# A change to a kernel

A Trainium2 kernel in Tile for eight cores. Each change is traced through the code before it is run; then its result is given, and at the end why.

## The inputs

From the reference program:

~~~python
D_MODEL = 1024
BATCH = 1
SEQ = 512
DEPTH = 1
GRID_W = 64
MIX_WIDTH = D_MODEL
NA_HEADS = 8
NA_WIDTH = MIX_WIDTH // 2
NA_HEAD_DIM = NA_WIDTH // NA_HEADS
NA_WIN_ROWS = 8
NA_WIN_COLS = 16
HG_HEADS = 4
HG_WIDTH = MIX_WIDTH // 4
HG_VAL_DIM = HG_WIDTH // HG_HEADS
HG_KEY_DIM = 64
HG_KWIDTH = HG_HEADS * HG_KEY_DIM
HG_CHUNK = 64
MEM_TOKENS = 256
MEM_HEADS = 4
MEM_WIDTH = MIX_WIDTH // 4
MEM_HEAD_DIM = MEM_WIDTH // MEM_HEADS
IN_SPLITS = (NA_WIDTH, NA_WIDTH, NA_WIDTH,
             HG_KWIDTH, HG_KWIDTH, HG_KWIDTH,
             HG_WIDTH, HG_WIDTH,
             MEM_WIDTH)
IN_WIDTH = sum(IN_SPLITS)
PEER_HEADS = 8
PEER_NKEYS = 128
PEER_TOPK = 16
PEER_QDIM = 256
N_EXPERTS = PEER_NKEYS * PEER_NKEYS
PEER_BLOCK = 128
RMS_EPS = 1e-6
kernel_name = 'hybrid_natten_hgrn2_memxattn_peer_encoder'
_drawn_inputs = setup_float32
def setup_float32(seed: int = 0) -> dict:
    key = jax.random.key(0)
    ks = jax.random.split(key, 16)
    nrm = lambda k, shape, scale: jax.random.normal(k, shape, jnp.float32) * scale
    return {
        'x': nrm(ks[0], (BATCH, SEQ, D_MODEL), 1.0),
        'mem': nrm(ks[1], (BATCH, MEM_TOKENS, D_MODEL), 1.0),
        'attn_norm_g': 1.0 + nrm(ks[2], (DEPTH, D_MODEL), 0.02),
        'w_in': nrm(ks[3], (DEPTH, D_MODEL, IN_WIDTH), D_MODEL ** -0.5),
        'na_rpb': nrm(ks[4], (DEPTH, NA_HEADS, 2 * NA_WIN_ROWS - 1, 2 * NA_WIN_COLS - 1), 0.1),
        'hg_lower_bound': nrm(ks[5], (2, DEPTH + 1, HG_KWIDTH), 0.1),
        'hg_out_norm_g': 1.0 + nrm(ks[6], (DEPTH, HG_WIDTH), 0.02),
        'mem_norm_g': 1.0 + nrm(ks[7], (DEPTH, D_MODEL), 0.02),
        'w_mem_kv': nrm(ks[8], (DEPTH, D_MODEL, 2 * MEM_WIDTH), D_MODEL ** -0.5),
        'w_out': nrm(ks[9], (DEPTH, MIX_WIDTH, D_MODEL), MIX_WIDTH ** -0.5),
        'ffn_norm_g': 1.0 + nrm(ks[10], (DEPTH, D_MODEL), 0.02),
        'peer_w_query': nrm(ks[11], (DEPTH, D_MODEL, PEER_HEADS * PEER_QDIM), D_MODEL ** -0.5),
        'peer_sub_keys': nrm(ks[12], (DEPTH, PEER_HEADS, 2, PEER_NKEYS, PEER_QDIM // 2), (PEER_QDIM // 2) ** -0.5),
        'peer_u': nrm(ks[13], (DEPTH, N_EXPERTS, D_MODEL), D_MODEL ** -0.5),
        'peer_v': nrm(ks[14], (DEPTH, N_EXPERTS, D_MODEL), 0.5),
        'final_norm_g': 1.0 + nrm(ks[15], (D_MODEL,), 0.02),
    }
def setup_float32(seed=0):
    import zlib
    import numpy as np
    out = dict(_drawn_inputs(seed))
    spreads = {}
    factors = {'hg_out_norm_g': 13.135,
     'mem_norm_g': 5.814,
     'final_norm_g': 8.187,
     'na_rpb': 6.743,
     'ffn_norm_g': 3.519}
    for name, (base, spread) in spreads.items():
        noise = np.random.default_rng([zlib.crc32(name.encode()), seed]).standard_normal(out[name].shape)
        drawn = base * np.exp(spread * noise) if base else spread * noise
        out[name] = __import__('jax').numpy.asarray(drawn.astype(out[name].dtype))
    for name, factor in factors.items():
        out[name] = (out[name] * factor).astype(out[name].dtype)
    return out
def setup_inputs():
    return {k: jnp.asarray(v).astype(jnp.bfloat16) for k, v in setup_float32(0).items()}
~~~

## The kernel

This version passes the check below. Parts that the changes do not touch are left out, as marked.

~~~python
import heapq
import ml_dtypes
import numpy as np
import concourse.bass as bass
from concourse import mybir
BF = mybir.dt.bfloat16
F32 = mybir.dt.float32
I32 = mybir.dt.int32
U32 = mybir.dt.uint32
U16 = mybir.dt.uint16
ALU = mybir.AluOpType
ACT = mybir.ActivationFunctionType
AX = mybir.AxisListType
GROUPS = [list(range(8))]
EPS = 1e-6
# ... lines 16 to 22 left out
C_FLIP, C_NAM, C_CAUS, C_IOTA, C_SEL, C_KEY, C_CODE, C_END = 0, 128, 192, 448, 576, 640, 896, 996
# ... lines 24 to 26 left out
def _cand_codes():
    code = []
    for a0, na, nb in CAND_ROWS:
        for a in range(a0, a0 + na):
            for b in range(nb):
                code.append(a * 16 + b)
    return np.array(code, dtype=np.int32)
def _table():
    eye = np.eye(128, dtype=np.float32)
# ... lines 36 to 38 left out
    namask = np.tile(np.where(inwin, 0.0, -30000.0)[::-1], (2, 1))
    flip = np.kron(np.eye(2), np.eye(64)[::-1])
# ... lines 41 to 44 left out
    code = np.tile(_cand_codes(), (128, 1))
    words = lambda a: np.ascontiguousarray(a).view(ml_dtypes.bfloat16)
    table = np.zeros((8, 128, C_END), dtype=ml_dtypes.bfloat16)
    for c in range(8):
        parts = [_bf(flip), _bf(namask), words(causal), _bf(iota),
                 _bf(eye[:, (c % 2) * 64:(c % 2) * 64 + 64]), words(key), words(code)]
        table[c] = np.concatenate(parts, axis=1)
    return table
def _merge(*chains):
    heap = [(t, n, c) for n, (t, c) in enumerate(chains)]
    heapq.heapify(heap)
    while heap:
        t, n, c = heapq.heappop(heap)
        dt = next(c, None)
        if dt is not None:
            heapq.heappush(heap, (t + dt, n, c))
def kernel(tc, ins, outs):
    nc = tc.nc
    out = outs[0]
# ... lines 64 to 72 stand in the diff
    both = [np.concatenate([eye_f, 0 * eye_f], axis=1), np.concatenate([0 * eye_f, eye_f[::-1]], axis=1)]
    perm_d = nc.inline_tensor(_bf(np.stack([both[c % 2] for c in range(8)])), name="c_perm")
    eye_d = nc.inline_tensor(_bf(np.eye(128)), name="c_eye")
    rpb_d = nc.dram_tensor("rpb_pad", [1, 640], BF)
    x, mem, w_in = ins["x"][0], ins["mem"][0], ins["w_in"][0]
    w_kv, w_out, w_q = ins["w_mem_kv"][0], ins["w_out"][0], ins["peer_w_query"][0]
    u_sh, v_sh = ins["peer_u"][0], ins["peer_v"][0]
    def sync_after(inst, earlier, why):
        tc.add_manual_dep(inst.ins, earlier.ins.name,
                          mybir.DependencyInfo(mybir.DependencyClass.Sync, mybir.DependencyReason.DATA), reason=why)
    A2A = "R P S F -> S P R F"
    AG = "R P F -> S P R F"
    with tc.sbuf_pool(name="const", bufs=1) as cp, \
         tc.sbuf_pool(name="big", bufs=1) as bp, \
         tc.psum_pool(name="ps", bufs=8) as pp:
# ... lines 88 to 102 stand in the diff
        tab = cp.tile([128, C_END], BF, name="tab")
        eyet = cp.tile([128, 128], BF, name="eyet")
        eye = eyet[:]
        permt = cp.tile([128, 2, 128], BF, name="permt")
        perm = permt[:]
        flip = tab[:, C_FLIP:C_FLIP + 128]
        namask = tab[:, C_NAM:C_NAM + 64]
        causal = tab[:, C_CAUS:C_CAUS + 256].bitcast(I32)
        iota = tab[:, C_IOTA:C_IOTA + 128]
        sel = tab[:, C_SEL:C_SEL + 64]
        key = tab[:, C_KEY:C_KEY + 256].bitcast(I32)
        code = tab[:, C_CODE:C_CODE + 2 * NCAND].bitcast(I32)
# ... lines 115 to 117 left out
        wo = bp.tile([128, 8, 1024], BF, name="wo")
        wq = bp.tile([128, 8, 256], BF, name="wq")
        sk = bp.tile([128, 2, 128], BF, name="sk")
        xo = bp.tile([64, 1024], BF, name="xo")
# ... lines 122 to 129 stand in the diff
            for _ in range(n):
                if utq[0] >= 32:
                    return
                e, hf = utq[0] // 2, utq[0] % 2
                utq[0] += 1
                pt = bank([128, 4, 128], BF)
                for kk_ in range(4):
                    k = hf * 4 + kk_
                    T.transpose(out=pt[:, kk_, :], in_=us[:, e, k * 128:(k + 1) * 128], identity=eye)
                (V.tensor_copy if hf and both else S.copy)(out=uT[:, hf * 4:hf * 4 + 4, e * 128:(e + 1) * 128], in_=pt[:])
# ... lines 140 to 189 stand in the diff
            wcols(448, 2816 + hh * 64)
            big = []
            def throttled(dst, src, depth=3):
                d_ = SP.dma_start(out=dst, in_=src)
                if len(big) >= depth:
                    sync_after(d_, big[-depth], "few loads in flight beside the exchanges")
                big.append(d_)
            SP.dma_start(out=xo[:], in_=x[bass.ds(pid * 64, 64), :])
            for hf in range(2):
                for q in range(2):
                    throttled(wo[hf * 64:hf * 64 + 64, q * 4:q * 4 + 4, :],
                              w_out[hf * 512 + q * 256:hf * 512 + q * 256 + 256, :].rearrange("(r p) d -> p r d", p=64))
            SP.dma_start(out=sk[:], in_=ins["peer_sub_keys"][0][bass.ds(pid, 1), :, :, :].rearrange("o c n q -> (o n) c q"))
            throttled(us[:, 0:1, :], u_sh[0:128, :].rearrange("(e p) d -> p e d", p=128))
            throttled(us[:, 1:2, :], u_sh[128:256, :].rearrange("(e p) d -> p e d", p=128))
            throttled(wq[:], w_q[:, bass.ds(pid * 256, 256)].rearrange("(k p) c -> p k c", p=128))
            for e in range(2, 16):
                throttled(us[:, e:e + 1, :], u_sh[e * 128:e * 128 + 128, :].rearrange("(e p) d -> p e d", p=128))
            junk = cp.tile([128, 1024], BF, name="junk")
# ... lines 209 to 247 stand in the diff
                pzv = bank([128, 4, 64])
                for i in range(4):
                    for k in range(8):
                        T.matmul(pzv[:, i, :], lhsT=hT[:, k, i * 128:(i + 1) * 128], rhs=wz[:, k, 0:64], start=(k == 0), stop=(k == 7))
                yield 1.4
# ... lines 253 to 262 stand in the diff
                    hf, bl = j // 2, j % 2
                    for e, b in enumerate((j, 3 - j)):
# ... lines 265 to 291 stand in the diff
                lf = wp.tile([128, 256], F32, name="lf")
# ... lines 293 to 299 stand in the diff
                bb3 = bb[:].rearrange("p (c t) -> p c t", t=32)
                yield 0.7
                dl = wp.tile([128, 8, 32], F32, name="dl")
                V.tensor_tensor(out=dl[:], in0=bb3[:, :, 31:32].to_broadcast([128, 8, 32]), in1=bb3, op=ALU.subtract)
                dec = wp.tile([128, 16], F32, name="dec")
                for vh in range(2):
                    for hf in range(2):
                        S.activation(out=dec[vh * 64:vh * 64 + 64, hf * 8:hf * 8 + 8], in_=bb3[hf * 64:hf * 64 + 64, :, 31], func=ACT.Exp)
# ... lines 308 to 337 stand in the diff
                        for vh in range(2):
                            T.matmul(pu[vh * 64:vh * 64 + 64, :, j * 4 + q], lhsT=kn[:, q, j, :], rhs=vn[:, j, vh * 32:vh * 32 + 32],
                                     start=True, stop=True, skip_group_check=True)
                S.activation(out=ek[:], in_=dd[:], func=ACT.Exp, scale=-1.0)
                S.activation(out=eq[:], in_=dd[:], func=ACT.Exp)
                yield 0.7
                kt = wp.tile([128, 256], BF, name="kt")
                V.tensor_tensor(out=kt[:], in0=kk[:], in1=ek[:], op=ALU.mult)
                for vh in range(2):
                    for hf in range(2):
                        S.activation(out=eb[vh * 64:vh * 64 + 64, hf * 256:hf * 256 + 256], in_=bb[hf * 64:hf * 64 + 64, :], func=ACT.Exp)
                yield 0.4
                sst = wp.tile([128, 32, 16], BF, name="sst")
                V.tensor_tensor_scan(out=sst[:].rearrange("p v c -> p (v c)"), data0=decx[:].rearrange("p v c -> p (v c)"),
                                     data1=pu[:].rearrange("p v c -> p (v c)"), initial=0.0, op0=ALU.mult, op1=ALU.add)
                qt = wp.tile([128, 256], BF, name="qt")
                pq2 = pqd[:].rearrange("p a b -> p (a b)")
                for hf in range(2):
                    rows = slice(hf * 64, hf * 64 + 64)
                    V.tensor_tensor(out=qt[rows, :], in0=pq2[rows, hf * 256:hf * 256 + 256], in1=eq[rows, :], op=ALU.mult)
                q2 = wp.tile([128, 512], BF, name="q2")
                V.tensor_tensor(out=q2[:], in0=pq2, in1=eb[:], op=ALU.mult)
                yield 1.6
                pas = []
                for hf in range(2):
                    rows = slice(hf * 64, hf * 64 + 64)
                    pa = bank([128, 2, 128])
                    for bl in range(2):
                        cs = slice(bl * 128, bl * 128 + 128)
                        T.matmul(pa[:, bl, :], lhsT=kt[rows, cs], rhs=qt[rows, cs], start=True, stop=True)
                    pas.append(pa)
                yield 0.8
                for hf in range(2):
                    V.copy_predicated(out=atm[:, hf * 2:hf * 2 + 2, :], mask=causal.unsqueeze(1).to_broadcast([128, 2, 128]), data=pas[hf][:])
# ... lines 372 to 374 left out
                for vh in range(2):
                    vsl = slice(vh * 32, vh * 32 + 32)
                    po = bank([128, 4, 32])
                    for j in range(4):
                        T.matmul(po[:, j, :], lhsT=atm[:, j, :], rhs=vn[:, j, vsl], start=(j == 0), stop=False, skip_group_check=True)
                    for j in range(4):
                        for q in range(4):
                            c = j * 4 + q
                            if c:
                                T.matmul(po[q * 32:q * 32 + 32, j, :], lhsT=q2[vh * 64:vh * 64 + 64, c * 32:c * 32 + 32],
                                         rhs=sst[vh * 64:vh * 64 + 64, :, c - 1], start=False, stop=True, skip_group_check=True,
                                         tile_position=(vh * 64, q * 32))
                    (V.tensor_copy if vh else S.copy)(out=osb[:, :, vsl], in_=po[:])
                yield 1.2
                pot = bank([128, 512])
                for j in range(4):
                    for e, b in enumerate((j, 3 - j)):
                        T.matmul(pot[64:128, j * 128:(j + 1) * 128], lhsT=osb[:, b, :], rhs=perm[:, e, :], start=(e == 0), stop=(e == 1),
                                 tile_position=(0, 64))
                pv2 = pot[64:128, :].rearrange("p (s t) -> p s t", s=8)
                S.copy(out=send_hg[64:128, 0:4, 0:64], in_=pv2[:, 0:4])
                V.tensor_copy(out=send_hg[64:128, 4:8, 0:64], in_=pv2[:, 4:8])
                yield 0.5
# ... lines 398 to 411 stand in the diff
                yield 0.8
            def na_tile(i):
                psx = bank([128, 512])
                j0 = 6 - 2 * i
                T.matmul(psx[:], lhsT=flip, rhs=bm2[:, j0 * 64:j0 * 64 + 512], start=True, stop=False)
                T.matmul(psx[:], lhsT=qT[:, i * 128:(i + 1) * 128], rhs=kT[:], start=False, stop=True)
                yield 1.0
                nm = rp.tile([128, 1], F32, name="nm")
                V.tensor_reduce(out=nm[:], in_=psx[:], axis=AX.X, op=ALU.max, negate=True)
                yield 0.75
                pr = rp.tile([128, 512], BF, name="pr")
                sm = rp.tile([128, 1], F32, name="sm")
                S.activation(out=pr[:], in_=psx[:], func=ACT.Exp, bias=nm[:], accum_out=sm[:])
                yield 0.8
                V.reciprocal(out=sm[:], in_=sm[:])
                ptp = bank([128, 4, 128], BF)
                for kb in range(4):
                    T.transpose(out=ptp[:, kb, :], in_=pr[:, kb * 128:(kb + 1) * 128], identity=eye)
                yield 0.6
                PTi = rp.tile([128, 4, 128], BF, name="PTi")
                (V.tensor_copy if i % 2 else S.copy)(out=PTi[:], in_=ptp[:])
                yield 0.6
                pon = bank([128, 64])
                for kb in range(4):
                    T.matmul(pon[:], lhsT=PTi[:, kb, :], rhs=zN[:, kb, 0:64], start=(kb == 0), stop=(kb == 3))
                yield 0.4
                S.activation(out=ona[:, i, :], in_=pon[:], func=ACT.Copy, scale=sm[:])
                yield 0.2
            def na_out():
                pna = bank([64, 512], BF)
                for i in range(4):
                    T.transpose(out=pna[:, i * 128:(i + 1) * 128], in_=ona[:, i, :], identity=eye)
                yield 0.4
                V.tensor_copy(out=send_na[:], in_=pna[:].rearrange("p (s t) -> p s t", s=8))
# ... lines 446 to 462 stand in the diff
                        T.transpose(out=pt[:, k, :], in_=ms[:, i, k * 128:(k + 1) * 128], identity=eye)
# ... lines 464 to 480 stand in the diff
                    rhs = hT[:, k, :].rearrange("p (s t) -> p s t", s=8)[:, :, bass.ds(par * 32, 32)]
                    T.matmul(pzd[:].rearrange("p (s t) -> p s t", s=8), lhsT=wz[:, k, 384:512], rhs=rhs, start=(k == 0), stop=(k == 7))
                yield 1.2
                mqT = wp.tile([64, 256], BF, name="mqT")
                s8 = lambda a: a.rearrange("p (s t) -> p s t", s=8)
                mine = s8(rT[:])[:, :, bass.ds(par * 32, 32)]
                V.scalar_tensor_tensor(out=s8(mqT[:]), in0=s8(pzd[64:128, :]), scalar=0.125, in1=mine[64:128], op0=ALU.mult, op1=ALU.mult)
# ... lines 488 to 494 stand in the diff
                    T.matmul(pms[:, i, :], lhsT=mqT[:, i * 128:(i + 1) * 128], rhs=mkT[:], start=True, stop=True)
                S.activation(out=sg[:], in_=sg[:], func=ACT.Exp, scale=-1.0)
                yield 0.4
                nmm = wp.tile([128, 2], F32, name="nmm")
                V.tensor_reduce(out=nmm[:], in_=pms[:], axis=AX.X, op=ALU.max, negate=True)
                yield 0.2
                S.activation(out=sg[:], in_=sg[:], func=ACT.Ln, bias=1.0)
# ... lines 502 to 504 left out
                for i in range(2):
                    S.activation(out=mp[:, i, :], in_=pms[:, i, :], func=ACT.Exp, bias=nmm[:, i:i + 1], accum_out=smm[:, i:i + 1])
                yield 0.3
                S.activation(out=sg[:], in_=sg[:], func=ACT.Exp, scale=-1.0)
                yield 0.3
                V.reciprocal(out=smm[:], in_=smm[:])
# ... lines 511 to 517 stand in the diff
                    for m in range(2):
                        T.transpose(out=pmt[:, m, i * 128:(i + 1) * 128], in_=mp[:, i, m * 128:(m + 1) * 128], identity=eye)
                yield 0.6
                mPT = wp.tile([128, 2, 256], BF, name="mPT")
                V.tensor_copy(out=mPT[:], in_=pmt[:])
# ... lines 523 to 534 stand in the diff
            skT = bp.tile([128, 2, 128], BF, name="skT")
            V.tensor_copy(out=skT[:], in_=pst[:])
        with tc.manual_schedule(), \
             tc.sbuf_pool(name="workb", bufs=1, reuse_waits="tile") as wp, \
             tc.sbuf_pool(name="rotb", bufs=2, reuse_waits="tile") as rp:
            px = bank([128, 8, 64])
            for dt in range(8):
                T.matmul(px[:, dt, :], lhsT=xo[:, dt * 128:(dt + 1) * 128], rhs=eye[0:64, 0:64], start=(dt == 0), stop=False, skip_group_check=True)
# ... lines 543 to 545 left out
            with tc.collective(replica_groups=GROUPS, shared_outs=[mixT[:], recv_hg[:]], sems=3) as cc:
                i0 = cc.remote_dma_broadcast_einops(mix_me, send_me[64:128], remote_sem=cc.sems[0], rearrange=A2A)
                i1 = cc.remote_dma_broadcast_einops(mixT[0:64], send_na[:], remote_sem=cc.sems[1], rearrange=A2A)
                i2 = cc.remote_dma_broadcast_einops(recv_hg[64:128], send_hg[64:128], remote_sem=cc.sems[2], rearrange=A2A)
# ... lines 550 to 553 left out
            R = slice(64, 128)
# ... lines 555 to 562 left out
            V.tensor_tensor(out=hgo[R], in0=rv[:, :, 0, 0:64], in1=rv[:, :, 1, 0:64], op=ALU.add)
            hsq = wp.tile([128, 256], BF, name="hsq")
            hgof = hgo[R].rearrange("p a b -> p (a b)")
            V.tensor_tensor(out=hsq[R], in0=hgof, in1=hgof, op=ALU.mult)
            phs = bank([128, 256])
            T.matmul(phs[R, :], lhsT=ones[R, 0:64], rhs=hsq[R, :], start=True, stop=True, tile_position=(64, 64))
            px_in((6, 7))
            hrs = wp.tile([128, 256], F32, name="hrs")
            rstd_of(hrs[R, :], phs[R, :], 64, rows=R)
            hg2 = wp.tile([128, 4, 64], F32, name="hg2")
            V.tensor_tensor(out=hg2[R].rearrange("p h (q t) -> p h q t", q=2), in0=rv[:, :, :, 64:96],
                            in1=hgn[R].unsqueeze(2).unsqueeze(3).to_broadcast([64, 4, 2, 32]), op=ALU.mult)
            V.tensor_tensor(out=hgo[R], in0=hgo[R], in1=hg2[R], op=ALU.mult)
            V.tensor_tensor(out=mixT[R, 0:4, :], in0=hgo[R], in1=hrs[R].rearrange("p (h t) -> p h t", h=4), op=ALU.mult)
# ... lines 577 to 579 left out
            S.activation(out=xsq[:], in_=px[:], func=ACT.Square)
            xg = wp.tile([128, 8, 64], F32, name="xg")
            V.tensor_tensor(out=xg[:], in0=px[:], in1=gff.unsqueeze(2).to_broadcast([128, 8, 64]), op=ALU.mult)
            u_transposes(1)
            pss = bank([128, 64])
            for k in range(8):
                T.matmul(pss[:], lhsT=ones[:], rhs=xsq[:, k, :], start=(k == 0), stop=(k == 7))
            r1 = wp.tile([128, 64], F32, name="r1")
            rstd_of(r1[:], pss[:], 1024)
            h2m = wp.tile([128, 8, 64], BF, name="h2m")
            V.tensor_tensor(out=h2m[:], in0=xg[:], in1=r1[:].unsqueeze(1).to_broadcast([128, 8, 64]), op=ALU.mult)
            x1T = wp.tile([128, 8, 64], F32, name="x1T")
            S.copy(out=x1T[:], in_=px[:])
# ... lines 593 to 599 left out
            def dense1(e):
# ... lines 601 to 605 left out
                d_ = SP.dma_start(out=vs[:, e:e + 1, :], in_=v_sh[e * 128:(e + 1) * 128, :].rearrange("(e p) d -> p e d", p=128))
                if e > 1:
                    sync_after(d_, gelus[e - 2], "spread the loads of v")
                gelus.append(g_)
# ... lines 610 to 614 left out
            def routing():
                qph = wp.tile([128, 2, 512], BF, name="qph")
                qpl = wp.tile([128, 2, 512], BF, name="qpl")
                for c in range(2):
# ... lines 619 to 622 left out
                    S.copy(out=qph[:, c, :], in_=pqf)
                    V.tensor_tensor(out=qpl[:, c, :], in0=pqf, in1=qph[:, c, :], op=ALU.subtract)
# ... lines 625 to 627 left out
                for i2 in range(2):
                    psc = bank([128, 4, 128])
                    for ii in range(2):
                        for c in range(2):
                            cs = slice((i2 * 2 + ii) * 128, (i2 * 2 + ii + 1) * 128)
                            T.matmul(psc[:, ii * 2 + c, :], lhsT=qph[:, c, cs], rhs=skT[:, c, :], start=True, stop=False)
                            T.matmul(psc[:, ii * 2 + c, :], lhsT=qpl[:, c, cs], rhs=skT[:, c, :], start=False, stop=True)
                    V.scalar_tensor_tensor(out=scv[:, i2 * 4:i2 * 4 + 4, :].bitcast(I32), in0=psc[:].bitcast(I32), scalar=-128,
                                           in1=key.unsqueeze(1).to_broadcast([128, 4, 128]), op0=ALU.bitwise_and, op1=ALU.bitwise_or)
                def top16(js, src, dst):
                    for j in js:
                        V.max(out=dst(j)[:, 0:8], in_=src(j))
                    for j in js:
                        V.match_replace(out=src(j), in_to_replace=dst(j)[:, 0:8], in_values=src(j), imm_value=POOL_NEG)
                    for j in js:
                        V.max(out=dst(j)[:, 8:16], in_=src(j))
# ... lines 644 to 652 left out
                for a0, na, nb in CAND_ROWS:
                    o = cand[:, :, off:off + na * nb].rearrange("p i (a b) -> p i a b", a=na)
                    V.tensor_tensor(out=o, in0=top[:, :, 0, a0:a0 + na].unsqueeze(3).to_broadcast([128, 4, na, nb]),
                                    in1=top[:, :, 1, 0:nb].unsqueeze(2).to_broadcast([128, 4, na, nb]), op=ALU.add)
                    off += na * nb
                V.scalar_tensor_tensor(out=cand[:].bitcast(I32), in0=cand[:].bitcast(I32), scalar=-256,
                                       in1=code.unsqueeze(1).to_broadcast([128, 4, NCAND]), op0=ALU.bitwise_and, op1=ALU.bitwise_or)
# ... lines 660 to 666 left out
                V.tensor_copy(out=cab[:], in_=ca[:].unsqueeze(3).to_broadcast([128, 2, 64, 2]))
                pick = wp.tile([128, 4, 3, 16], BF, name="pick")
                gx = wp.tile([128, 4, 16], F32, name="gx")
                V.tensor_tensor(out=gx[:], in0=best[:], in1=best[:, :, 0:1].to_broadcast([128, 4, 16]), op=ALU.subtract)
                yield 3.0
                S.activation(out=gx[:], in_=gx[:], func=ACT.Exp)
                gs = wp.tile([128, 4], F32, name="gs")
                ohs = [rp.tile([128, 4, 16, 16], BF, name="oh") for _ in range(2)]
                for c in range(2):
                    V.tensor_tensor(out=ohs[c][:].rearrange("p i k (a d) -> p (i k) a d", d=2), in0=cab[:, c].unsqueeze(2).to_broadcast([128, 64, 8, 2]),
                                    in1=iota[:, 0:16].rearrange("p (a d) -> p a d", d=2).unsqueeze(1).to_broadcast([128, 64, 8, 2]), op=ALU.is_equal)
                for c in range(2):
                    V.tensor_tensor(out=ohs[c][:], in0=ohs[c][:], in1=tkb[:, :, c, :].unsqueeze(2).to_broadcast([128, 4, 16, 16]), op=ALU.mult)
                for c in range(2):
                    with nc.allow_low_precision(reason="one nonzero integer below 128 per sum"):
                        V.tensor_reduce(out=pick[:, :, c, :], in_=ohs[c][:], axis=AX.X, op=ALU.add)
                V.tensor_reduce(out=gs[:], in_=gx[:], axis=AX.X, op=ALU.add)
                V.reciprocal(out=gs[:], in_=gs[:])
                V.tensor_tensor(out=pick[:, :, 2, :], in0=gx[:], in1=gs[:].unsqueeze(2).to_broadcast([128, 4, 16]), op=ALU.mult)
                pick2 = wp.tile([128, 4, 2, 48], BF, name="pick2")
                V.tensor_copy(out=pick2[:], in_=pick[:].rearrange("p i a c -> p i (a c)").unsqueeze(2).to_broadcast([128, 4, 2, 48]))
# ... lines 688 to 699 left out
                pkTr.append(pkT)
                V.tensor_copy(out=pkT[:], in_=ppk[:].unsqueeze(3).to_broadcast([128, 3, 64, 2]))
# ... lines 702 to 704 left out
            def gates(q):
                pkT = pkTr[0]
                ts = slice(q * 16, q * 16 + 16)
                ob = wo[:, q % 2 * 4:q % 2 * 4 + 2, :].rearrange("p a (b c) -> p (a b) c", c=128)
                oa = wo[:, q % 2 * 4 + 2:q % 2 * 4 + 4, :].rearrange("p a (b c) -> p (a b) c", c=128)
                io = iota.rearrange("p (a d) -> p a d", d=2).unsqueeze(1).to_broadcast([128, 16, 64, 2])
                dup = lambda a: pkT[:, a, ts, :].unsqueeze(2).to_broadcast([128, 16, 64, 2])
# ... lines 712 to 715 left out
                V.tensor_tensor(out=oa4, in0=oa4, in1=dup(2), op=ALU.mult)
                yield 3.4
                gsend = rp.tile([128, 8, 16, 16], BF, name="gsend", tag="gs")
                grecv = rp.tile([128, 8, 16, 16], BF, name="grecv", tag="gr")
                for t4 in range(4):
# ... lines 721 to 723 left out
                    S.copy(out=gsend[:].rearrange("p s e t -> p t s e")[:, t4 * 4:t4 * 4 + 4],
# ... lines 725 to 732 left out
            def gate_mult(q, e0, e1):
                ts = slice(q * 16, q * 16 + 16)
                V.tensor_tensor(out=ge[:, e0:e1, :, ts], in0=ge[:, e0:e1, :, ts],
                                in1=grecvs[q][:, :, e0:e1].rearrange("p r e t -> p e r t"), op=ALU.mult)
# ... lines 737 to 743 left out
            _merge((0.0, routing()), (0.1, dense1_chain()), (19.5, gate_chain()))
# ... lines 745 to 804 left out
~~~

## The check

Each version is built for the chip and then run in the instruction-level simulator with its race detector on. The run must end, and the outputs must be finite and agree with the reference within bounds. A version can fail by a data race, a semaphore race, a deadlock, NaN or inf, wrong values, a read of memory that it has not written, or a refusal by the build. The simulator fills memory that was never written with NaN and refuses most reads of bytes that still belong to an earlier tile. Tile gives a tile its slot at its first write; tiles of one tag take their slots in the order in which the code first writes them, while other ready work may be reordered; a deadlock over slots is found when the kernel is built.

## Change 1, to the kernel above

~~~diff
--- before.py
+++ after.py
@@ -64,9 +64,6 @@
     V, S, P, T = nc.vector, nc.scalar, nc.gpsimd, nc.tensor
     SP = nc.sync
     S.preload_act_table_set("natural_log_exp_and_others")
-    pid = nc.partition_id()
-    par = pid % 2
-    hh = pid // 2
     table_d = nc.inline_tensor(_table(), name="c_table")
     zero_d = nc.inline_tensor(_bf(np.zeros((2, 64))), name="c_zero")
     eye_f = np.eye(128, dtype=np.float32)
@@ -88,15 +85,11 @@
         def bank(shape, dt=F32):
             return pp.tile(shape, dt, name="bk", tag="bk")
         epsc = cp.tile([128, 1], F32, name="epsc")
-        V.memset(epsc[:], EPS)
         ones = cp.tile([128, 128], BF, name="ones")
-        V.memset(ones[:], 1.0)
         startm = cp.tile([128, 8, 32], F32, name="startm")
-        V.memset(startm[:], 1.0)
-        V.memset(startm[:, :, 0:1], 0.0)
-        gr = cp.tile([30, 128], BF, name="gr")
-        V.memset(gr[:], 0.0)
+        gr = cp.tile([28, 128], BF, name="gr")
         ga = cp.tile([8, 128], BF, name="ga")
+        glb = cp.tile([2, 128], BF, name="glb")
         def rstd_of(r, ss, n, rows=slice(0, 128)):
             S.activation(out=r, in_=ss, func=ACT.Ln, scale=1.0 / n, bias=epsc[rows, :])
             S.activation(out=r, in_=r, func=ACT.Exp, scale=-0.5)
@@ -122,8 +115,9 @@
         send_na = bp.tile([64, 8, 64], BF, name="send_na")
         send_me = bp.tile([128, 8, 32], BF, name="send_me")
         send_hg = bp.tile([128, 8, 96], BF, name="send_hg")
-        gcol = cp.tile([128, 30], F32, name="gcol")
-        gme, gff, gfin, hgn, lbr = gcol[:, 0:8], gcol[:, 8:16], gcol[:, 16:24], gcol[:, 24:28], gcol[:, 28:30]
+        gcol = cp.tile([128, 28], F32, name="gcol")
+        gme, gff, gfin, hgn = gcol[:, 0:8], gcol[:, 8:16], gcol[:, 16:24], gcol[:, 24:28]
+        lbr = cp.tile([128, 2], F32, name="lbr")
         gat = cp.tile([128, 8], F32, name="gat")
         utq = [0]
         def u_transposes(n=1, both=True):
@@ -140,50 +134,63 @@
         with tc.manual_schedule(), \
              tc.sbuf_pool(name="work", bufs=1) as wp, tc.sbuf_pool(name="rot", bufs=4) as rp:
             hT = wp.tile([128, 8, 512], BF, name="hT")
-            zeros = hT[:, 0, :]
-            V.memset(zeros, 0.0)
             eb = wp.tile([128, 512], F32, name="eb")
-            def warm(n):
-                pw = bank([128, 512])
-                for _ in range(n):
-                    T.matmul(pw[:], lhsT=ones[:], rhs=zeros, start=True, stop=True)
             xs = wp.tile([128, 4, 1024], BF, name="xs")
             wz = wp.tile([128, 8, 512], BF, name="wz")
             ms = wp.tile([128, 2, 1024], BF, name="ms")
             wk = wp.tile([128, 8, 128], BF, name="wk")
             bt = wp.tile([128, 14, 64], BF, name="bt")
+            kn = wp.tile([128, 4, 4, 64], BF, name="kn")
+            atm = wp.tile([128, 4, 128], BF, name="atm")
+            bm = wp.tile([128, 14, 64], BF, name="bm")
+            onesf = wp.tile([128, 128], F32, name="onesf")
+            def rows8(dst, nm):
+                src = ins[nm] if nm == "final_norm_g" else ins[nm][0]
+                P.dma_start(out=dst, in_=src[:].rearrange("(k p) -> k p", p=128) if nm == "final_norm_g" else src.rearrange("(k p) -> k p", p=128))
+            V.memset(ones[:], 1.0)
+            V.memset(epsc[:], EPS)
+            V.memset(gr[:], 0.0)
+            V.memset(startm[:], 1.0)
+            V.memset(startm[:, :, 0:1], 0.0)
+            rows8(ga[:], "attn_norm_g")
+            for i in range(4):
+                SP.dma_start(out=xs[:, i, :], in_=x[i * 128:(i + 1) * 128, :])
+                if i == 0:
+                    SP.dma_start(out=eye, in_=eye_d[:, :])
+            pid = nc.partition_id()
+            par = pid % 2
+            hh = pid // 2
+            def warm(n):
+                pw = bank([128, 128])
+                for _ in range(n):
+                    T.matmul(pw[:], lhsT=ones[:], rhs=ones[:], start=True, stop=True)
             def wcols(col, st):
                 return SP.dma_start(out=wz[:, :, col:col + 64], in_=w_in[:, bass.ds(st, 64)].rearrange("(k p) c -> p k c", p=128))
-            def rows8(dst, nm):
-                src = ins[nm] if nm == "final_norm_g" else ins[nm][0]
-                P.dma_start(out=dst, in_=src.rearrange("(k p) -> k p", p=128) if nm != "final_norm_g" else src[:].rearrange("(k p) -> k p", p=128))
-            SP.dma_start(out=xs[:, 0, :], in_=x[0:128, :])
-            SP.dma_start(out=eye, in_=eye_d[:, :])
-            for i in range(1, 4):
-                SP.dma_start(out=xs[:, i, :], in_=x[i * 128:(i + 1) * 128, :])
             P.dma_start(out=bass.AP(rpb_d[:, :].tensor, 0, [[529, 2], [1, 64]]), in_=zero_d[:, :])
             P.dma_start(out=rpb_d[0:1, 64:529], in_=ins["na_rpb"][0].rearrange("h a b -> h (a b)")[bass.ds(pid, 1), :])
-            rows8(ga[:], "attn_norm_g")
             for hf in range(2):
-                P.dma_start(out=gr[28:30, hf * 64:hf * 64 + 64],
+                P.dma_start(out=glb[:, hf * 64:hf * 64 + 64],
                             in_=ins["hg_lower_bound"][bass.ds(par, 1), :, bass.ds(hh * 64, 64)].rearrange("o l c -> (o l) c"))
             rows8(gr[0:8, :], "mem_norm_g")
-            base = rpb_d[:, :]
-            for rr in range(2):
-                src = bass.AP(base.tensor, 64 + (1 - rr) * 31 - 48, [[1, 64], [31, 14], [1, 64]])
-                P.dma_start(out=bt[rr * 64:(rr + 1) * 64, :, :], in_=src)
             rows8(gr[8:16, :], "ffn_norm_g")
             rows8(gr[16:24, :], "final_norm_g")
             P.dma_start(out=gr[24:28, 64:128], in_=ins["hg_out_norm_g"][0].rearrange("(h v) -> h v", v=64))
+            P.memset(onesf[:], 1.0)
+            P.memset(kn[:], 0.0)
+            P.memset(atm[:], 0.0)
             wcols(64, 1792 + par * 256 + hh * 64)
             SP.dma_start(out=perm, in_=perm_d[bass.ds(pid, 1), :, :].rearrange("o p (e a) -> (o p) e a", e=2))
             wcols(128, 1536 + hh * 64)
             wcols(192, 2304 + hh * 64)
-            SP.dma_start(out=ms[:], in_=mem.rearrange("(m p) d -> p m d", p=128))
             wcols(256, pid * 64)
             wcols(320, 512 + pid * 64)
+            base = rpb_d[:, :]
+            for rr in range(2):
+                src = bass.AP(base.tensor, 64 + (1 - rr) * 31 - 48, [[1, 64], [31, 14], [1, 64]])
+                SP.dma_start(out=bt[rr * 64:(rr + 1) * 64, :, :], in_=src)
+            SP.dma_start(out=tab[:], in_=table_d[bass.ds(pid, 1), :, :].rearrange("o p c -> (o p) c"))
+            SP.dma_start(out=ms[:], in_=mem.rearrange("(m p) d -> p m d", p=128))
             wcols(0, 1024 + pid * 64)
-            SP.dma_start(out=tab[:], in_=table_d[bass.ds(pid, 1), :, :].rearrange("o p c -> (o p) c"))
             SP.dma_start(out=wk[:, :, 0:64], in_=w_kv[:, bass.ds(hh * 64, 64)].rearrange("(k p) c -> p k c", p=128))
             SP.dma_start(out=wk[:, :, 64:128], in_=w_kv[:, bass.ds(256 + hh * 64, 64)].rearrange("(k p) c -> p k c", p=128))
             wcols(384, 2560 + hh * 64)
@@ -209,39 +216,57 @@
             zN = wp.tile([128, 4, 256], BF, name="zN")
             rx = wp.tile([128, 4], F32, name="rx")
             rT = wp.tile([128, 512], F32, name="rT")
-            onesf = wp.tile([128, 128], F32, name="onesf")
             diag = eb[:].rearrange("p (i t) -> p i t", i=4)
-            P.memset(onesf[:], 1.0)
             lbf = cp.tile([128, 3], F32, name="lbf")
-            warm(4)
+            warm(34)
             pga = bank([128, 8], BF)
             T.transpose(out=pga[:], in_=ga[:], identity=eye[0:8, 0:8])
             V.tensor_copy(out=gat[:], in_=pga[:])
+            plb = bank([128, 2], BF)
+            pzf = bank([128, 4, 64])
             for i in range(4):
                 S.activation(out=junk[:], in_=xs[:, i, :], func=ACT.Square, accum_out=rx[:, i:i + 1])
+                if i == 2:
+                    rstd_of(rx[:, 0:3], rx[:, 0:3], 1024)
                 sl = slice(i * 128, i * 128 + 128)
                 pt = bank([128, 8, 128], BF)
                 for k in range(8):
                     T.transpose(out=pt[:, k, :], in_=xs[:, i, k * 128:(k + 1) * 128], identity=eye)
                 V.tensor_tensor(out=hT[:, :, sl], in0=pt[:], in1=gat[:].unsqueeze(2).to_broadcast([128, 8, 128]), op=ALU.mult)
-            rstd_of(rx[:], rx[:], 1024)
-            pzf = bank([128, 4, 64])
+            rstd_of(rx[:, 3:4], rx[:, 3:4], 1024)
+            T.transpose(out=plb[:], in_=glb[:], identity=eye[0:2, 0:2])
+            V.tensor_copy(out=lbr[:], in_=plb[:])
+            V.tensor_tensor(out=lbf[:, 0:1], in0=lbr[:, 1:2], in1=lbr[:, 0:1], op=ALU.subtract)
+            S.activation(out=lbf[:, 1:2], in_=lbf[:, 0:1], func=ACT.Exp)
             for i in range(4):
                 for k in range(8):
                     T.matmul(pzf[:, i, :], lhsT=hT[:, k, i * 128:(i + 1) * 128], rhs=wz[:, k, 64:128], start=(k == 0), stop=(k == 7))
             for i in range(4):
                 V.tensor_scalar(out=zN[:, i, 64:128], in0=pzf[:, i, :], scalar1=rx[:, i:i + 1], scalar2=-80.0, op0=ALU.mult, op1=ALU.max)
+            V.tensor_scalar(out=lbf[:, 1:2], in0=lbf[:, 1:2], scalar1=1.0, scalar2=None, op0=ALU.add)
+            V.reciprocal(out=lbf[:, 0:1], in_=lbf[:, 1:2])
+            V.tensor_scalar(out=lbf[:, 1:2], in0=lbf[:, 0:1], scalar1=-1.0, scalar2=1.0, op0=ALU.mult, op1=ALU.add)
+            V.tensor_scalar(out=lbf[:, 2:3], in0=lbf[:, 1:2], scalar1=-1.0, scalar2=None, op0=ALU.mult)
+            P.tensor_tensor(out=diag, in0=eye.unsqueeze(1).to_broadcast([128, 4, 128]), in1=rx[:].unsqueeze(2).to_broadcast([128, 4, 128]), op=ALU.mult)
+            P.tensor_tensor(out=bm[:], in0=bt[:], in1=namask.unsqueeze(1).to_broadcast([128, 14, 64]), op=ALU.add)
             pzq = bank([128, 4, 128])
-            for i in range(4):
-                for k in range(8):
-                    T.matmul(pzq[:, i, :], lhsT=hT[:, k, i * 128:(i + 1) * 128], rhs=wz[:, k, 128:256], start=(k == 0), stop=(k == 7))
+            def zq():
+                for i in range(4):
+                    for k in range(8):
+                        T.matmul(pzq[:, i, :], lhsT=hT[:, k, i * 128:(i + 1) * 128], rhs=wz[:, k, 128:256], start=(k == 0), stop=(k == 7))
+                yield 1.6
+                V.tensor_tensor(out=zN[:, :, 128:256], in0=pzq[:], in1=rx[:].unsqueeze(2).to_broadcast([128, 4, 128]), op=ALU.mult)
+            def gains():
+                pgc = bank([128, 28], BF)
+                T.transpose(out=pgc[:], in_=gr[:], identity=eye[0:28, 0:28])
+                yield 0.4
+                V.tensor_copy(out=gcol[:], in_=pgc[:])
+                P.tensor_tensor(out=wk[:], in0=wk[:], in1=gme.unsqueeze(2).to_broadcast([128, 8, 128]), op=ALU.mult)
             def row_scales():
-                for i in range(4):
-                    V.tensor_scalar(out=diag[:, i, :], in0=eye, scalar1=rx[:, i:i + 1], scalar2=None, op0=ALU.mult)
                 prt = bank([128, 4, 128])
                 for i in range(4):
                     T.matmul(prt[:, i, :], lhsT=onesf[:], rhs=diag[:, i, :], start=True, stop=True)
-                yield 1.2
+                yield 1.3
                 S.copy(out=rT[:], in_=prt[:].rearrange("p a b -> p (a b)"))
                 yield 0.5
             def na_v():
@@ -253,10 +278,19 @@
                 V.tensor_tensor(out=zN[:, :, 0:64], in0=pzv[:], in1=rx[:].unsqueeze(2).to_broadcast([128, 4, 64]), op=ALU.mult)
                 yield 0.5
             vn = wp.tile([128, 4, 64], BF, name="vn")
-            kn = wp.tile([128, 4, 4, 64], BF, name="kn")
-            atm = wp.tile([128, 4, 128], BF, name="atm")
-            P.memset(kn[:], 0.0)
-            P.memset(atm[:], 0.0)
+            pv_ = bank([128, 4, 64])
+            pqd = bank([128, 4, 128])
+            def hg_qv():
+                for j in range(4):
+                    for e, b in enumerate((j, 3 - j)):
+                        T.matmul(pv_[:, j, :], lhsT=perm[:, e, :], rhs=zN[:, b, 192:256], start=(e == 0), stop=(e == 1))
+                yield 0.4
+                S.copy(out=vn[:], in_=pv_[:])
+                for j in range(4):
+                    for h2_ in range(2):
+                        for e, b in enumerate((j, 3 - j)):
+                            T.matmul(pqd[h2_ * 64:h2_ * 64 + 64, j, :], lhsT=zN[:, b, 128:192], rhs=perm[:, e, :], start=(e == 0), stop=(e == 1))
+                yield 0.5
             def hgrn():
                 pf_ = bank([128, 2, 128])
                 for j in range(4):
@@ -265,27 +299,8 @@
                         T.matmul(pf_[hf * 64:(hf + 1) * 64, bl, :], lhsT=zN[:, b, 64:128], rhs=perm[:, e, :], start=(e == 0), stop=(e == 1))
                 fg = wp.tile([128, 256], F32, name="fg")
                 S.activation(out=fg[:], in_=pf_[:].rearrange("p a b -> p (a b)"), func=ACT.Exp, scale=-1.0)
-                V.tensor_tensor(out=zN[:, :, 128:256], in0=pzq[:], in1=rx[:].unsqueeze(2).to_broadcast([128, 4, 128]), op=ALU.mult)
-                pgc = bank([128, 30], BF)
-                T.transpose(out=pgc[:], in_=gr[:], identity=eye[0:30, 0:30])
-                V.tensor_copy(out=gcol[:], in_=pgc[:])
-                V.tensor_tensor(out=lbf[:, 0:1], in0=lbr[:, 1:2], in1=lbr[:, 0:1], op=ALU.subtract)
-                S.activation(out=lbf[:, 1:2], in_=lbf[:, 0:1], func=ACT.Exp)
-                V.tensor_scalar(out=lbf[:, 1:2], in0=lbf[:, 1:2], scalar1=1.0, scalar2=None, op0=ALU.add)
-                V.reciprocal(out=lbf[:, 0:1], in_=lbf[:, 1:2])
-                V.tensor_scalar(out=lbf[:, 1:2], in0=lbf[:, 0:1], scalar1=-1.0, scalar2=1.0, op0=ALU.mult, op1=ALU.add)
-                V.tensor_scalar(out=lbf[:, 2:3], in0=lbf[:, 1:2], scalar1=-1.0, scalar2=None, op0=ALU.mult)
                 yield 0.4
                 S.activation(out=fg[:], in_=fg[:], func=ACT.Ln, bias=1.0)
-                pv_ = bank([128, 4, 64])
-                for j in range(4):
-                    for e, b in enumerate((j, 3 - j)):
-                        T.matmul(pv_[:, j, :], lhsT=perm[:, e, :], rhs=zN[:, b, 192:256], start=(e == 0), stop=(e == 1))
-                pqd = bank([128, 4, 128])
-                for j in range(4):
-                    for h2_ in range(2):
-                        for e, b in enumerate((j, 3 - j)):
-                            T.matmul(pqd[h2_ * 64:h2_ * 64 + 64, j, :], lhsT=zN[:, b, 128:192], rhs=perm[:, e, :], start=(e == 0), stop=(e == 1))
                 yield 0.45
                 S.activation(out=fg[:], in_=fg[:], func=ACT.Exp, scale=-1.0)
                 yield 0.45
@@ -293,7 +308,6 @@
                 S.activation(out=lf[:], in_=fg[:], func=ACT.Ln, scale=lbf[:, 1:2], bias=lbf[:, 0:1])
                 kk = wp.tile([128, 256], F32, name="kk")
                 V.tensor_scalar(out=kk[:], in0=fg[:], scalar1=lbf[:, 2:3], scalar2=lbf[:, 1:2], op0=ALU.mult, op1=ALU.add)
-                S.copy(out=vn[:], in_=pv_[:])
                 yield 0.6
                 bb = wp.tile([128, 256], F32, name="bb")
                 V.tensor_tensor_scan(out=bb[:], data0=startm[:].rearrange("p c t -> p (c t)"), data1=lf[:], initial=0.0, op0=ALU.mult, op1=ALU.add)
@@ -308,30 +322,25 @@
                 yield 0.4
                 S.activation(out=dl[:], in_=dl[:], func=ACT.Exp)
                 dd = wp.tile([128, 256], F32, name="dd")
-                V.tensor_tensor(out=dd[:].rearrange("p (c t) -> p c t", t=32), in0=bb3, in1=bb3[:, :, 15:16].to_broadcast([128, 8, 32]), op=ALU.subtract)
+                P.tensor_tensor(out=dd[:].rearrange("p (c t) -> p c t", t=32), in0=bb3, in1=bb3[:, :, 15:16].to_broadcast([128, 8, 32]), op=ALU.subtract)
+                P.tensor_scalar(out=dd[:], in0=dd[:], scalar1=-80.0, scalar2=80.0, op0=ALU.max, op1=ALU.min)
                 yield 0.45
                 k2 = wp.tile([128, 256], BF, name="k2")
                 V.tensor_tensor(out=k2[:], in0=kk[:], in1=dl[:].rearrange("p c t -> p (c t)"), op=ALU.mult)
-                V.tensor_scalar(out=dd[:], in0=dd[:], scalar1=-80.0, scalar2=80.0, op0=ALU.max, op1=ALU.min)
                 V.memset(dec[:, 0:1], 0.0)
                 decx = wp.tile([128, 32, 16], F32, name="decx")
                 P.tensor_copy(out=decx[:], in_=dec[:].unsqueeze(1).to_broadcast([128, 32, 16]))
                 yield 0.5
-                pks = []
-                for hf in range(2):
-                    rows = slice(hf * 64, hf * 64 + 64)
-                    pk = bank([128, 2, 64], BF)
-                    for bl in range(2):
-                        T.transpose(out=pk[:, bl, :], in_=k2[rows, bl * 128:bl * 128 + 128], identity=eye[rows, rows])
-                    pks.append(pk)
+                pk = bank([128, 2, 2, 64], BF)
+                for bl in range(2):
+                    T.transpose(out=pk[:, bl].rearrange("p a b -> p (a b)"), in_=k2[:, bl * 128:bl * 128 + 128], identity=eye)
                 eq = wp.tile([128, 256], F32, name="eq")
                 ek = wp.tile([128, 256], F32, name="ek")
                 yield 0.3
                 for q in range(4):
                     qs = slice(q * 32, q * 32 + 32)
-                    S.copy(out=kn[qs, q, 0:2, :], in_=pks[0][qs])
-                    V.tensor_copy(out=kn[qs, q, 2:4, :], in_=pks[1][qs])
-                yield 0.8
+                    (V.tensor_copy if q % 2 else S.copy)(out=kn[qs, q].rearrange("p (hf bl) k -> p bl hf k", hf=2), in_=pk[qs])
+                yield 0.6
                 pu = bank([128, 32, 16])
                 for j in range(4):
                     for q in range(4):
@@ -398,14 +407,11 @@
             qT = wp.tile([64, 512], BF, name="qT")
             kT = wp.tile([64, 512], BF, name="kT")
             ona = wp.tile([128, 4, 64], BF, name="ona")
-            bm = wp.tile([128, 14, 64], BF, name="bm")
             bm2 = bm[:].rearrange("p a b -> p (a b)")
             def na_qk():
                 pqk = bank([128, 512])
                 for k in range(8):
                     T.matmul(pqk[:], lhsT=wz[:, k, 256:384], rhs=hT[:, k, :], start=(k == 0), stop=(k == 7))
-                P.tensor_tensor(out=bm[:], in0=bt[:], in1=namask.unsqueeze(1).to_broadcast([128, 14, 64]), op=ALU.add)
-                P.tensor_tensor(out=wk[:], in0=wk[:], in1=gme.unsqueeze(2).to_broadcast([128, 8, 128]), op=ALU.mult)
                 yield 2.2
                 V.scalar_tensor_tensor(out=qT[:], in0=pqk[0:64, :], scalar=0.125, in1=rT[0:64, :], op0=ALU.mult, op1=ALU.mult)
                 V.tensor_tensor(out=kT[:], in0=pqk[64:128, :], in1=rT[64:128, :], op=ALU.mult)
@@ -446,17 +452,9 @@
                 yield 0.5
             mT = wp.tile([128, 8, 256], BF, name="mT")
             mkT = wp.tile([64, 256], BF, name="mkT")
-            mv = wp.tile([128, 2, 64], BF, name="mv")
+            kv = wp.tile([128, 2, 128], BF, name="kv")
             rm = wp.tile([128, 2], F32, name="rm")
-            def mem_kv():
-                for i in range(2):
-                    S.activation(out=junk[:], in_=ms[:, i, :], func=ACT.Square, accum_out=rm[:, i:i + 1])
-                    yield 1.1
-                rstd_of(rm[:], rm[:], 1024)
-                yield 0.4
-                for i in range(2):
-                    V.tensor_scalar(out=ms[:, i, :], in0=ms[:, i, :], scalar1=rm[:, i:i + 1], scalar2=None, op0=ALU.mult)
-                    yield 0.5
+            def mem_t():
                 for i in range(2):
                     pt = bank([128, 8, 128], BF)
                     for k in range(8):
@@ -464,17 +462,25 @@
                     yield 0.7
                     (V.tensor_copy if i else S.copy)(out=mT[:, :, i * 128:(i + 1) * 128], in_=pt[:])
                     yield 0.5
-                pmk = bank([64, 256])
-                for k in range(8):
-                    T.matmul(pmk[:], lhsT=wk[:, k, 0:64], rhs=mT[:, k, :], start=(k == 0), stop=(k == 7))
-                yield 1.2
-                V.tensor_copy(out=mkT[:], in_=pmk[:])
-                pmv = bank([128, 2, 64])
+            def mem_kv():
+                for i in range(2):
+                    S.activation(out=junk[:], in_=ms[:, i, :], func=ACT.Square, accum_out=rm[:, i:i + 1])
+                    yield 1.1
+                rstd_of(rm[:], rm[:], 1024)
+                yield 0.4
+                pkv = bank([128, 2, 128])
                 for i in range(2):
                     for k in range(8):
-                        T.matmul(pmv[:, i, :], lhsT=mT[:, k, i * 128:(i + 1) * 128], rhs=wk[:, k, 64:128], start=(k == 0), stop=(k == 7))
-                yield 0.8
-                S.copy(out=mv[:], in_=pmv[:])
+                        T.matmul(pkv[:, i, :], lhsT=mT[:, k, i * 128:(i + 1) * 128], rhs=wk[:, k, :], start=(k == 0), stop=(k == 7))
+                yield 1.1
+                for i in range(2):
+                    S.activation(out=kv[:, i, :], in_=pkv[:, i, :], func=ACT.Copy, scale=rm[:, i:i + 1])
+                yield 0.5
+                pmk = bank([64, 256], BF)
+                for i in range(2):
+                    T.transpose(out=pmk[:, i * 128:(i + 1) * 128], in_=kv[:, i, 0:64], identity=eye)
+                yield 0.3
+                V.tensor_copy(out=mkT[:], in_=pmk[:])
                 yield 0.1
                 pzd = bank([128, 256])
                 for k in range(8):
@@ -488,7 +494,7 @@
                 zg = wp.tile([64, 256], F32, name="zg")
                 V.tensor_tensor(out=s8(zg[:]), in0=s8(pzd[0:64, :]), in1=mine[0:64], op=ALU.mult)
                 sg = wp.tile([64, 256], F32, name="sgate")
-                V.tensor_scalar(out=sg[:], in0=zg[:], scalar1=-80.0, scalar2=None, op0=ALU.max)
+                P.tensor_scalar(out=sg[:], in0=zg[:], scalar1=-80.0, scalar2=None, op0=ALU.max)
                 yield 0.6
                 pms = bank([128, 2, 256])
                 for i in range(2):
@@ -511,7 +517,7 @@
                 for i in range(2):
                     V.tensor_scalar(out=mp[:, i, :], in0=mp[:, i, :], scalar1=smm[:, i:i + 1], scalar2=None, op0=ALU.mult)
                 yield 0.5
-                V.tensor_tensor(out=send_hg[64:128, :, 64:96], in0=zg[:].rearrange("p (s t) -> p s t", s=8),
+                P.tensor_tensor(out=send_hg[64:128, :, 64:96], in0=zg[:].rearrange("p (s t) -> p s t", s=8),
                                 in1=sg[:].rearrange("p (s t) -> p s t", s=8), op=ALU.mult)
                 pmt = bank([128, 2, 256], BF)
                 for i in range(2):
@@ -523,12 +529,13 @@
                 yield 0.5
                 pmo = bank([128, 256])
                 for m in range(2):
-                    T.matmul(pmo[64:128, :], lhsT=mv[:, m, :], rhs=mPT[:, m, :], start=(m == 0), stop=(m == 1), tile_position=(0, 64))
+                    T.matmul(pmo[64:128, :], lhsT=kv[:, m, 64:128], rhs=mPT[:, m, :], start=(m == 0), stop=(m == 1), tile_position=(0, 64))
                 yield 0.5
                 V.tensor_copy(out=send_me[64:128], in_=pmo[64:128, :].rearrange("p (s t) -> p s t", s=8))
                 yield 0.4
-            _merge((18.8, hgrn()), (18.9, row_scales()), (21.4, na_qk()), (23.7, na_v()), (24.4, na_tile(0)), (25.3, na_tile(1)),
-                   (26.2, na_tile(2)), (27.1, na_tile(3)), (31.6, na_out()), (21.5, mem_kv()))
+            _merge((16.8, hgrn()), (16.9, zq()), (18.6, row_scales()), (19.0, hg_qv()), (19.8, na_qk()), (20.2, gains()),
+                   (20.5, mem_kv()), (21.0, mem_t()), (23.0, na_tile(0)), (23.4, na_v()),
+                   (23.9, na_tile(1)), (24.8, na_tile(2)), (25.7, na_tile(3)), (29.8, na_out()))
             pst = bank([128, 2, 128], BF)
             for c in range(2):
                 T.transpose(out=pst[:, c, :], in_=sk[:, c, :], identity=eye)
~~~

### Trace

1. The hunks in order.
- Setup: `pid`, `par` and `hh` move down. The memsets of `epsc`, `ones`, `startm` and `gr` move down. `gr` goes from 30 to 28 rows; `glb` [2,128] is new.
- `gcol` goes from 30 to 28 columns; `lbr` becomes a tile [128,2].
- Load phase: `zeros` is gone and `warm` uses `ones`. `kn`, `atm`, `bm`, `onesf` are declared earlier. The `x` loads come first, and the `bt` loads move from `P` to `SP`.
- Norm and projection: `rstd_of` is split into columns 0:3 and 3:4. `plb` and the `lbf` chain come early. `diag` and `bm` are made on `P`. `zq`, `gains` and `hg_qv` become chains.
- `hgrn`: `dd` goes to `P`; two `pks` banks become one `pk`.
- Memory: `mem_t` is separate, `mv` becomes `kv`, and the scale by `rm` comes after the projection. Two gate operations go to `P`. The `_merge` times are new.

2. Setup. Do any printed lines use `pid` before its new place? The lines between are `x` loads, the `eye` load, `rows8(ga[:], "attn_norm_g")` and memsets; none uses it. `wcols`, `rpb` and `glb` loads follow it. `ones` and `epsc` are written before `warm(34)` and the first `rstd_of`. `V.memset(gr[:], 0.0)` precedes the row loads 0:8, 8:16, 16:24 and 24:28, so row 27 is the last and all 28 are written. `ga` has 8 full rows from its load.

3. Does a slice still point at columns 28:30? `gme, gff, gfin, hgn` end at 28. `lbr` is filled by `V.tensor_copy(out=lbr[:], in_=plb[:])`, from a transpose of `glb`, whose halves 0:64 and 64:128 are both loaded. The transpose is [2,128] to [128,2], with identity `eye[0:2, 0:2]`. The Trainium skill's PSUM page says a 2-byte transpose writes pairs into whole words; counts 2 and 28 are even. Closed.

4. Padded bias table. Writes are `P.dma_start(out=bass.AP(rpb_d...[[529, 2], [1, 64]])`, elements 0..63 and 529..592, and `rpb_d[0:1, 64:529]`. The reads, now on `SP`, start at 47 for rr=0 and 16 for rr=1. The furthest is 47+63+13·31+63 = 576, so every element read is written.
Who orders the `SP` read after the `P` writes? No semaphore is written by hand. The Trainium skill's DMA page says that even two DMAs of one queue are not ordered and the completion semaphore is needed. So the earlier placement on `P` also needed a tracked dependency, and this version names the same tensor through `base.tensor`. Tile generates semaphores from recorded accesses. The order holds if that tracking covers this DRAM tensor across queues; this stays as a residual risk. A wait on `SP` closes no cycle: the `P` writes wait on nothing later in `SP` than the `x` and `eye` loads.

5. First phase. `warm` reads only `ones`; `hT` is filled by four slices of 128 columns before any projection. Trip i=2 writes rx column 2 and then converts 0:3; trip i=3 writes column 3, converted by `rx[:, 3:4]` after the loop. No column is converted twice. `zN[:, i, 64:128]`, `diag` and `zq` all read `rx` afterwards.

6. `diag` on `P` reads `eye` and `rx` in SBUF and writes `eb`, which is SBUF float32. `prt` reads it at 18.6; `hgrn` overwrites `eb` only at 22.35. `onesf` has its memset earlier. `bm` reads `bt` and `namask`, both loaded by `SP` earlier in the code. No PSUM operand reaches `P`.

7. Merge by hand, for `hgrn`: `pf_` 16.8; `Ln` 17.2; `Exp` 17.65; `lf`, `kk` 18.1; `bb` 18.7; `dl`, `dec` 19.4; `dd` 19.8; `k2`, `decx` 20.25; `pk` 20.75; `kn` copies 21.05; `pu` 21.65; `kt`, `eb` 22.35; scan and `q2` 22.75; `pas` 24.35; predicated copy 25.15.
`zq` writes `zN` 128:256 at 18.5, and `hg_qv` reads it at 19.0 and 19.4. `vn` and `pqd` are written at 19.4, before `pu` at 21.65 and `qt` at 22.75. Closed.

8. Does `mem_kv`, started before `mem_t`, read `mT` too early? `mem_t`: transposes 21.0, copy 21.7, transposes 22.2, copy 22.9. `mem_kv`: squares 20.5 and 21.6, `rstd_of` 22.7, projection 23.1. The second half of `mT` is in the code 0.2 ahead of its reader. `wk` is scaled on `P` at 20.6, after `gcol` is copied in the same step. Closed by 22.9 < 23.1.

9. Attention: `rT` is copied at 19.9, `qT` and `kT` are written at 22.0, `na_tile(0)` reads them at 23.0. `na_v` writes `zN` 0:64 at 24.8; tile 0 reads it at 26.75. Closed.

10. Banks, 8 slots. `pv_` and `pqd` are named early but first written in `hg_qv`. Near 21.65: `pqd`, `pqk`, `pu`, the `mem_t` bank, so 4. At 24.35: `psx` of tiles 0 and 1, `pzv`, two `pas`, so 5, since `pkv` ended at 24.2. At 24.7 `pmk` makes 6; at 24.8 `psx` 0 has gone (24.75), `pzv` is read before `psx` 2 is written, giving 5. Near 25.7: `psx` 1 may just have ended at 25.65, with `psx` 2 and 3, `ptp`, `pzd` and a `po` or two, at most 7. Step delays inside lines 372 to 374 are not printed, but `pas` are dead by then. No slot deadlock shows.

11. `pk`: transposing `k2[:, bl*128:+128]` puts token t on partitions and (hf, k) in columns, so `pk[t, bl, hf, k]`. The destination `"p (hf bl) k -> p bl hf k"` gives j = hf·2+bl, the old index (0:2 from half 0, 2:4 from half 1). All four q rows are copied: q=0 by `S`, 1 by `V`, 2 by `S`, 3 by `V`. The shared bank is read by two engines in different quadrants, and Tile serializes the two engines' reads of the one tile `pk` anyway.

12. Memory values. The row scale `rm` commutes with the projection: `kv` = (ms·wk)·rm per token, with tokens on partitions, as `scale=rm[:, i:i + 1]` needs. The two groups in `pkv` run one after another, so the second `start` clears no open sum. `pmk` transposes columns 0:64 into [64,256]; `pmo` takes 64:128 with K=128 tokens and M=64. `mkT` is written at 25.0 and read at 26.9. The bf16 rounding of the scaled `ms` is dropped, and `kv` is rounded to bf16 where `mkT` and `mv` were before.

13. `P` operands. `dd` and `sg` keep the same partitions. The last one reads `zg`, `sg` on 0..63 and writes `send_hg[64:128, :, 64:96]`. Is a shift by 64 partitions legal on this engine? The Trainium skill's GPSIMD page says core k works on its own 16 partitions for ordinary elementwise work, and that an instruction may need a wait when another core wrote its input; it states no refusal of differing start partitions. This is not settled by any printed line. The columns 64:96 are disjoint from the `hgrn` writes 0:64, so no race arises there. The dependence of `sg` on `S` and of `zg` on `V` is tracked.

14. Space: `kv` grows by 256 bytes, `glb` and `lbr` are small, and other tiles only move; no total can be formed.

15. Weighing. No certain fault was found. The riskiest accesses are the `SP` read of `rpb_d`, closed by the dependency on the same DRAM tensor that the earlier placement also needed, and the partition-shifted `P` write to `send_hg`, which stays open. A DRAM race or a refusal of the shifted operand would be the likeliest failures. The forecast is a pass.

Verdict before the run: it passes the check (chance of passing: 76 in 100).

### Result

The version produced NaN or inf.

~~~text
concourse.bass_interp.WorkerFailure: Worker process crashed during simulation: 1 (exit code 1), 2 (exit code 1), 3 (exit code 1), 4 (exit code 1), 5 (exit code 1), 6 (exit code 1), 7 (exit code 1), 8 (exit code 1)
Worker 1 raised bass_rust.NonfiniteError: bk_801 has 8192 nan elements, 25%
(The other workers' errors are in this exception's `raised`, and on stderr.)
~~~

## Trying a fix

The message gives `bk_801` 8192 NaN elements, 25% of 32768. `pna = bank([64, 512], BF)` has 32768 elements, and one of its four transposes fills 64 by 128, exactly 8192; the match of name and tile is inferred. In the new `_merge`, `na_tile(3)` starts at 25.7. Its yields before the write of `ona[:, 3, :]` are 1.0, 0.75, 0.8, 0.6, 0.6 and 0.4, so it comes at 29.85. `na_out()` starts at 29.8 and transposes all four slices, so the last is still unwritten. Before the change the times were 31.25 and 31.6. A repair that leaves every producer in place must emit the reader after 29.85. Moving `na_out()` to 30.2 restores the 0.35 gap and leaves every producer in place; `na_tile(2)` already writes at 28.95. No other printed chain start shows this slip.

~~~diff
--- before.py
+++ after.py
@@ -536,5 +536,5 @@
             _merge((16.8, hgrn()), (16.9, zq()), (18.6, row_scales()), (19.0, hg_qv()), (19.8, na_qk()), (20.2, gains()),
                    (20.5, mem_kv()), (21.0, mem_t()), (23.0, na_tile(0)), (23.4, na_v()),
-                   (23.9, na_tile(1)), (24.8, na_tile(2)), (25.7, na_tile(3)), (29.8, na_out()))
+                   (23.9, na_tile(1)), (24.8, na_tile(2)), (25.7, na_tile(3)), (30.2, na_out()))
             pst = bank([128, 2, 128], BF)
             for c in range(2):
~~~

All four slices of `ona` are now written in the code before `na_out()` transposes them, so Tile records the dependency and the values are finite. The last use of `pna` moves to 30.6, when all score and `pon` banks of the attention tiles have been read, so eight slots still suffice; no tile is added. The NaN may have hidden a fault in the `P` write shifted to partitions 64:128 or in the `SP` read of `rpb_d`, but neither seems likely. Chance of passing: 86 in 100.

The patched version passed the check.

The run confirms that the reader placed after 29.85 ends the NaN, and so the tie of `bk_801` to `pna`, until then inferred; the patched version was not run on a chip. The patch cures the fault. It gives up 0.4 of the earlier start planned for `na_out()`, of which about 0.05 was needed; the rest is margin. The shifted `P` write and the `rpb_d` read passed here without a test of their own.

## Why change 1 failed

The deciding rule comes from the code: `_merge` pops the smallest time and knows no data, so the start times and the yields alone fix which step the code issues first. A dependency that Tile records for a read can only follow a write that already stands in the code, and no wait here can bring a later one forward. Before the change only the chosen times protected these lines.

On a chip the run would be harmed too: the printed order sends old SBUF bytes in place of tile 3's attention output through `send_na`, and the later write never reaches `pna`.

The trace in hindsight. Step 9 went wrong. It followed the attention only as far as "tile 0 reads it at 26.75" and closed, and step 7 had promised the merge by hand only for `hgrn`. No step placed `(29.8, na_out())` against the end of `na_tile(3)`. Tiles 0 to 2 end at 27.15, 28.05 and 28.95, which is why exactly one block of four was missing. Step 8 used the same method properly, and its 22.9 < 23.1 recounts.

Step 15's ranking and its forecast of a pass were wrong in consequence. The two accesses it called riskiest, the `rpb_d` read on `SP` and the shifted `P` write to `send_hg`, stand unchanged in the patched version, so neither is this failure. Step 13 left the shift open on a core map counted from partition 0; the cores are counted from the operand's start partition.

To carry over. When start times or yields of hand-merged chains change, take each buffer that passes from one chain to another, add up the producer's yields to each write, and compare that with the consumer's first read of the same bytes, the final gathering chain included.
